# A change to a kernel

A Trainium2 kernel in Tile for eight cores. Each change is traced through the code before it is run; then its result is given, and at the end why.

## The inputs

From the reference program:

~~~python
D_MODEL = 2048
BATCH = 1
SEQ = 256
DEPTH = 1
CHUNK = 64
Q_BLOCK = 128
MIX_WIDTH = D_MODEL
MLA_HEADS = 8
MLA_Q_RANK = 512
MLA_KV_RANK = 256
MLA_NOPE_DIM = 128
MLA_ROPE_DIM = 64
MLA_V_DIM = 128
FOX_HEADS = 8
FOX_HEAD_DIM = 128
D_FF = 5632
MACARON_WEIGHT = 0.5
ROPE_THETA = 10000.0
EPS = 1e-6
N_MOD = 9
FOX_WIDTH = FOX_HEADS * FOX_HEAD_DIM
IN_SIZES = (MLA_Q_RANK, MLA_KV_RANK, MLA_ROPE_DIM, FOX_WIDTH, FOX_WIDTH, FOX_WIDTH, FOX_HEADS)
IN_WIDTH = sum(IN_SIZES)
IN_OFFSETS = tuple(int(v) for v in np.cumsum(IN_SIZES)[:-1])
kernel_name = "hybrid_mla_fox_macaron_adaln_block"
_drawn_inputs = setup_float32
def setup_float32(seed: int = 0) -> dict:
    key = jax.random.key(0)
    ks = jax.random.split(key, 32)
    f32 = jnp.float32
    L, D = DEPTH, D_MODEL
    def w(k, shape, fan_in, mult=1.0):
        return jax.random.normal(k, shape, f32) * (mult * fan_in ** -0.5)
    def gain(k, dim):
        return 1.0 + 0.05 * jax.random.normal(k, (L, dim), f32)
    return {
        "x": jax.random.normal(ks[0], (BATCH, SEQ, D), f32),
        "c": jax.random.normal(ks[1], (BATCH, D), f32),
        "w_ada": w(ks[2], (L, D, N_MOD * D), D, 0.5),
        "b_ada": 0.02 * jax.random.normal(ks[3], (L, N_MOD * D), f32),
        "g_ffn1_pre": gain(ks[4], D),
        "g_ffn1_post": gain(ks[5], D),
        "w1_gate": w(ks[6], (L, D, D_FF), D),
        "w1_up": w(ks[7], (L, D, D_FF), D),
        "w1_down": w(ks[8], (L, D_FF, D), D_FF),
        "g_mix_pre": gain(ks[9], D),
        "g_mix_post": gain(ks[10], D),
        "w_in": w(ks[11], (L, D, IN_WIDTH), D),
        "b_forget": jax.random.uniform(ks[12], (L, FOX_HEADS), f32, 1.0, 4.0),
        "g_q_a": gain(ks[13], MLA_Q_RANK),
        "w_uq": w(ks[14], (L, MLA_Q_RANK, MLA_HEADS * (MLA_NOPE_DIM + MLA_ROPE_DIM)), MLA_Q_RANK),
        "g_kv_a": gain(ks[15], MLA_KV_RANK),
        "w_ukv": w(ks[16], (L, MLA_KV_RANK, MLA_HEADS * (MLA_NOPE_DIM + MLA_V_DIM)), MLA_KV_RANK),
        "w_o": w(ks[17], (L, MIX_WIDTH, D), MIX_WIDTH),
        "g_ffn2_pre": gain(ks[18], D),
        "g_ffn2_post": gain(ks[19], D),
        "w2_gate": w(ks[20], (L, D, D_FF), D),
        "w2_up": w(ks[21], (L, D, D_FF), D),
        "w2_down": w(ks[22], (L, D_FF, D), D_FF),
    }
def setup_float32(seed=0):
    import zlib
    import numpy as np
    out = dict(_drawn_inputs(seed))
    spreads = {}
    factors = {'g_ffn1_pre': 5.306,
     'g_ffn1_post': 6.992,
     'g_mix_pre': 3.447,
     'g_mix_post': 3.882,
     'g_q_a': 8.0,
     'g_kv_a': 6.447,
     'g_ffn2_pre': 5.647,
     'g_ffn2_post': 8.0}
    for name, (base, spread) in spreads.items():
        noise = np.random.default_rng([zlib.crc32(name.encode()), seed]).standard_normal(out[name].shape)
        drawn = base * np.exp(spread * noise) if base else spread * noise
        out[name] = __import__('jax').numpy.asarray(drawn.astype(out[name].dtype))
    for name, factor in factors.items():
        out[name] = (out[name] * factor).astype(out[name].dtype)
    return out
def setup_inputs():
    return {k: jnp.asarray(v).astype(jnp.bfloat16) for k, v in setup_float32(0).items()}
~~~

## The kernel

This version passes the check below. Parts that the changes do not touch are left out, as marked.

~~~python
import math
import numpy as np
import ml_dtypes
import concourse.bass as bass
from concourse import mybir
F32 = mybir.dt.float32
BF = mybir.dt.bfloat16
FH = mybir.dt.float16
AF = mybir.ActivationFunctionType
OP = mybir.AluOpType
AX = mybir.AxisListType
P = 128
D = 2048
# ... lines 14 to 20 stand in the diff
    spec = {}
    for n in ("w1_gate", "w1_up", "w2_gate", "w2_up"):
        spec[n] = (None, None, a)
    for n in ("w1_down", "w2_down"):
        spec[n] = (None, a, None)
    return spec
def _consts():
    i = np.arange(P)
    ident = np.eye(P)
    chunk = np.where((i[None, :] // 64) <= (i[:, None] // 64), 0.0, NEG)
    causal = np.where(i[None, :] <= i[:, None], 0.0, NEG)
    cb = np.concatenate([ident, chunk, causal], axis=1).astype(ml_dtypes.bfloat16)
    s = -math.sqrt(128.0)
    tri = np.where(i[:, None] <= i[None, :], s, 0.0)
    u = np.concatenate([tri, np.full((P, P), s)], axis=1)
    half = 32
    inv = (np.float32(10000.0) ** (-np.arange(half, dtype=np.float32) / np.float32(half))).astype(np.float32)
    ang = np.arange(256, dtype=np.float32)[:, None] * inv[None, :]
    cos, sin = np.cos(ang).T, np.sin(ang).T
    c64 = np.concatenate([cos, cos], 0)
    s64 = np.concatenate([-sin, sin], 0)
# ... lines 42 to 47 stand in the diff
    G = [list(range(8))]
    cbn, cfn = _consts()
    cb_d = nc.inline_tensor(cbn, name="cb")
    cf_d = nc.inline_tensor(cfn, name="cf")
    import contextlib
    with contextlib.ExitStack() as st:
        sb = st.enter_context(tc.sbuf_pool(name="sb", bufs=1))
        wk = st.enter_context(tc.sbuf_pool(name="wk", bufs=2))
        wad = st.enter_context(tc.sbuf_pool(name="wad", bufs=6))
        w1p = st.enter_context(tc.sbuf_pool(name="w1p", bufs=1))
        pg = st.enter_context(tc.psum_pool(name="pg", bufs=3))
        py = st.enter_context(tc.psum_pool(name="py", bufs=2))
        ps = st.enter_context(tc.psum_pool(name="ps", bufs=3))
        def T(shape, dt, name):
            return sb.tile(shape, dt, name=name, tag=name)
        def W(shape, dt, name):
            return wk.tile(shape, dt, name=name, tag=name)
        def V(shape, dt, name):
            return w1p.tile(shape, dt, name=name, tag=name)
# ... lines 67 to 74 left out
            nc.scalar.activation(e[0:n, :], g, AF.Exp, scale=-1.0)
            nc.scalar.activation(e[0:n, :], e[0:n, :], AF.Ln, bias=1.0)
            nc.scalar.activation(e[0:n, :], e[0:n, :], AF.Exp, scale=-1.0)
            nc.vector.tensor_mul(e[0:n, :], e[0:n, :], g)
            nc.vector.tensor_mul(o, e[0:n, :], u)
# ... lines 80 to 92 stand in the diff
        def gather(dst, src, pattern):
            s = next(semi)
            i = cc.remote_dma_broadcast_einops(dst, src, remote_sem=s, repeat=pattern)
            cc.wait_inc(s, i, acquire=[dst])
        heavy = []
# ... lines 98 to 110 stand in the diff
        ident = cb[:, 0:P]
        identh_t = T([P, P], FH, "identh")
        nc.vector.tensor_copy(out=identh_t[:], in_=ident)
        identh = identh_t[:]
        chunkm = cb[:, P:2 * P]
        causalm = cb[:, 2 * P:3 * P]
        onesb_t = T([P, P], BF, "onesb")
        nc.vector.memset(onesb_t[:], 1.0)
        onesb = onesb_t[:]
        o256 = T([P, P], BF, "o256")
        nc.vector.memset(o256[:], 1.0 / 256)
        o512 = T([P, P], BF, "o512")
        nc.vector.memset(o512[:], 1.0 / 512)
        onesf_t = T([P, P], F32, "onesf")
        nc.vector.memset(onesf_t[:], 1.0)
        onesf = onesf_t[:]
# ... lines 127 to 132 stand in the diff
        for a in range(2):
            load(x_tok[a][:], ins["x"][0, a * P:(a + 1) * P, :])
        pid = nc.sync.partition_id()
        pidv = nc.vector.partition_id()
        for n, name in enumerate(names):
            nc.gpsimd.dma_start(out=par[16 + n * 16:32 + n * 16, :], in_=ins[name][0, :].rearrange("(k p) -> k p", p=P))
        def load_ada(j):
            tt = []
            for h in range(2):
                t = wad.tile([P, 8, 256], BF, name="wada", tag="wada")
                tt.append(t)
                for e in range(2):
                    r0 = h * 1024 + e * 512
                    src = ins["w_ada"][0, r0:r0 + 512, bass.ds(pid * 256 + j * D, 256)]
                    load(t[:, e * 4:(e + 1) * 4, :], src.rearrange("(k p) c -> p k c", p=P))
            return tt
        wa = {0: load_ada(0), 1: load_ada(1)}
        nc.sync.dma_start(out=bown[:].rearrange("j c p -> j (c p)"), in_=bv[:, bass.ds(pid * 256, 256)])
        wA = T([P, KD, 768], BF, "wA")
        wB = T([P, KD, 640], BF, "wB")
        wd = T([P, 6, D], BF, "wd")
        nc.gpsimd.memset(wd[64:128, 2, :], 0.0)
        hT = [T([P, 6, P], FH, f"hT{a}") for a in range(2)]
        for a in range(2):
            nc.gpsimd.memset(hT[a][64:128, 2, :], 0.0)
        def load_gu(pre, nm, c0, n, t, off, kp):
            src = ins[f"{pre}_{nm}"][0, :, c0:c0 + n].rearrange("(k p) c -> p k c", p=P)
            for k in range(0, KD, kp):
                load(t[:, k:k + kp, off:off + n], src[:, k:k + kp, :])
        def load_d(pre, g):
            c = slice(g * 512, (g + 1) * 512)
            src = ins[f"{pre}_down"]
            load(wd[:, 0:2, c], src[0, 0:256, c].rearrange("(f p) c -> p f c", p=P))
# ... lines 166 to 185 stand in the diff
        ce = T([P, 16], F32, "ce")
        nc.scalar.activation(ce[:], pT_ps[:, 0:16], AF.Exp, scale=-1.0)
        nc.vector.tensor_scalar(out=ce[:], in0=ce[:], scalar1=1.0, scalar2=None, op0=OP.add)
        nc.vector.reciprocal(out=ce[:], in_=ce[:])
        nc.vector.tensor_mul(cond[:], ce[:], pT_ps[:, 0:16])
        pT2 = ps.tile([P, 112], BF, name="pT2", tag="ps")
        nc.tensor.transpose(pT2[:, :], par[:, :], ident[0:112, 0:112])
# ... lines 193 to 195 left out
        def load_bias():
            bT = ps.tile([P, 2, 10], BF, name="bT", tag="ps")
            for c in range(2):
                nc.tensor.transpose(bT[:, c, 0:9], bown[:, c, :], ident[0:9, 0:9])
            nc.vector.tensor_copy(out=badaT[:].rearrange("p j c -> p c j"), in_=bT[:, :, 0:9])
        rope2 = cf[:, :]
        modown = {}
        def modvec(j):
            i = [i for i, v in enumerate(vsets) if j in v][0]
            if i not in modown:
                modown[i] = W([P, 2 * len(vsets[i])], F32, f"modown{i}")
            n = vsets[i].index(j)
            pm = ps.tile([P, 2], F32, name="pm", tag="ps")
            for c in range(2):
                for k in range(KD):
                    nc.tensor.matmul(pm[:, c:c + 1], lhsT=wa[j][k // 8][:, k % 8, c * P:(c + 1) * P],
                                     rhs=cond[:, k:k + 1], start=(k == 0), stop=(k == KD - 1))
# ... lines 213 to 215 left out
        def modsend(i):
            gather(modall[i][:], modown[i][:], "R p f -> S p R f")
        def mods(i):
            for j in vsets[i]:
                modvec(j)
            modsend(i)
        def mvec(j):
            for i, vs in enumerate(vsets):
                if j in vs:
                    n = vs.index(j)
                    return modall[i][:, :, 2 * n:2 * n + 2]
        def gain(i):
            return gains[:, i, :].rearrange("p (r c) -> p r c", c=2)
        def make_B(j_sc, gi, name):
            t = T([P, 8, 2], F32, name)
            nc.vector.scalar_tensor_tensor(out=t[:], in0=mvec(j_sc), scalar=1.0, in1=gain(gi), op0=OP.add, op1=OP.mult)
            return t[:].rearrange("p r c -> p (r c)")
        def make_A(j, gi, wgt, name):
            t = T([P, 8, 2], F32, name)
            nc.vector.scalar_tensor_tensor(out=t[:], in0=mvec(j), scalar=float(wgt), in1=gain(gi), op0=OP.mult, op1=OP.mult)
            return t[:].rearrange("p r c -> p (r c)")
        def make_S(j, name):
            t = T([P, 8, 2], F32, name)
            nc.vector.tensor_copy(out=t[:], in_=mvec(j))
            return t[:].rearrange("p r c -> p (r c)")
        xnT = [T([P, KD, P], FH, f"xnT{a}") for a in range(2)]
        h1 = xnT
        dgs = []
        for a in range(2):
            ss = W([P, 1], F32, "ss")
            junk = xnT[a][:].rearrange("p k t -> p (k t)").bitcast(BF)
            nc.scalar.activation(junk, x_tok[a][:], AF.Square, accum_out=ss[:])
            rs = W([P, 1], F32, "rs")
            rsqrt(rs[:], ss[:], 1.0 / D)
            dg = W([P, P], FH, "dg")
            nc.vector.tensor_scalar(out=dg[:], in0=ident, scalar1=rs[:], scalar2=None, op0=OP.mult)
            dgs.append(dg)
# ... lines 253 to 269 left out
        def own_xx():
            for a in range(2):
                sq = w1p.tile([P, 1, KD, 16], BF, name="xsq", tag="s3")
                nc.scalar.activation(sq[:, 0, :, :], xT[a][:], AF.Square)
                pst = colsums(sq[:], 1)
                nc.vector.tensor_copy(out=xx[a][:], in_=pst[:, 0, :])
        def warm(n):
            t = py.tile([P, 4, P], F32, name="warm", tag="yp")
            for _ in range(n):
                nc.tensor.matmul(t[:].rearrange("p a b -> p (a b)"), lhsT=ident, rhs=x_tok[0][:, 0:512], start=True, stop=True)
# ... lines 280 to 299 left out
        def gate_up(f, hk, a):
            t = pg.tile([P, 2, P], F32, name="gu", tag="gu")
            gu_mm(f, hk, t, 0)
            gu_mm(f, hk, t, 1)
            gu_act(f, a, t)
        def gate_up_split(f, hk, a):
            t = pg.tile([P, 2, P], F32, name="gu", tag="gu")
# ... lines 307 to 311 left out
        def gate_up2(hkf):
            tt = [pg.tile([P, 4, P], F32, name="gu2", tag="gu") for _ in range(2)]
            for a in range(2):
                for f in range(2):
                    gu_mm(f, hkf(a), tt[f][:, 2 * a:2 * a + 2, :], 0)
            for f in range(2):
                for a in range(2):
                    gu_mm(f, hkf(a), tt[f][:, 2 * a:2 * a + 2, :], 1)
                for a in range(2):
                    gu_act(f, a, tt[f][:, 2 * a:2 * a + 2, :])
        def gu_mm(f, hk, t, w):
            def mm(u, lf):
                for k in range(KD):
                    nc.tensor.matmul(t[:, u, :], lhsT=lf(k), rhs=hk(k), start=(k == 0), stop=(k == KD - 1))
            if f < 2:
                if w == 0:
                    mm(0, lambda k: wA[:, k, f * P:(f + 1) * P])
                else:
                    mm(1, lambda k: wB[:, k, f * P:(f + 1) * P])
            elif f == 2:
                if w == 0:
                    mm(0, lambda k: wA[:, k, 256:384])
            elif w == 0:
                mm(1, lambda k: wA[:, k, f * P:(f + 1) * P])
            else:
                mm(0, lambda k: wB[:, k, (f - 1) * P:f * P])
# ... lines 338 to 342 left out
        def proj_out(i, a, terms, fill=None, evac=None, step=2):
            ysend = wk.tile([P, 8, KD, 16], FH, name="ysend", tag="big4")
            for g in range(4):
                t = py.tile([P, 4, P], F32, name="yp", tag="yp")
                for jj in range(4):
                    dk = g * 4 + jj
                    for n, (lf, rhs) in enumerate(terms):
                        nc.tensor.matmul(t[:, jj, :], lhsT=lf(dk), rhs=rhs, start=(n == 0), stop=(n == len(terms) - 1))
                src = t[:].rearrange("p k (s t) -> p k s t", s=8)
                dst = ysend[:, :, g * 4:(g + 1) * 4, :].rearrange("p s k t -> p k s t")
                (evac or (nc.scalar.copy if g % 2 == 0 else nc.vector.tensor_copy))(out=dst, in_=src)
                if g % step == step - 1:
                    k0, k1 = (g + 1 - step) * 4, (g + 1) * 4
                    s = next(semi)
                    o = yrecv[i][a][:, :, k0 * 16:k1 * 16]
                    inc = cc.remote_dma_broadcast_einops(o, ysend[:, :, k0:k1, :].rearrange("p s k t -> p s (k t)"),
                                                         remote_sem=s, rearrange="R p S f -> S p R f")
                    cc.wait_inc(s, inc, acquire=[o])
                if fill:
                    fill(g)
            return yrecv[i][a]
        def go(g, n=1):
            for _ in range(n):
                next(g, None)
        def reduce_dve(yr):
            y = w1p.tile([P, KD, 16], F32, name="ysum", tag="xb")
            nc.vector.tensor_reduce(out=y[:].rearrange("p k t -> p (k t)"), in_=yr[:].rearrange("p r f -> p f r"),
                                    axis=AX.X, op=OP.add)
            return y
        def reduce(yr):
            yp = ps.tile([P, KD, 16], F32, name="ysum", tag="ps")
# ... lines 374 to 378 left out
        def bk(v):
            return v.unsqueeze(2).to_broadcast([P, KD, 16])
        def bt(v):
            return v.unsqueeze(1).to_broadcast([P, KD, 16])
        def colsums(sq, n):
            pst = ps.tile([P, n, 16], F32, name="pst", tag="ps")
            for k in range(KD):
                nc.tensor.matmul(pst[:], lhsT=onesb, rhs=sq[:, :, k, :], start=(k == 0), stop=(k == KD - 1))
            return pst
        def exchange(yr, a, A, B, S, i, after=None, dve=False):
            x, x2 = xT[a], xx[a]
            y = reduce_dve(yr) if dve else reduce(yr)
            s3 = V([P, 3, KD, 16], BF, "s3")
            t = V([P, KD, 16], F32, "yA")
            nc.scalar.activation(s3[:, 0, :, :], y[:], AF.Square)
            nc.vector.tensor_mul(t[:], y[:], bk(A))
            nc.scalar.activation(s3[:, 2, :, :], t[:], AF.Square)
            nc.vector.tensor_mul(s3[:, 1, :, :], x[:], t[:])
# ... lines 397 to 402 stand in the diff
            r = W([P, 16], F32, "r")
            rsqrt(r[:], pst[:, 0, :], 1.0 / D)
            u = W([P, 16], F32, "u")
            nc.vector.tensor_mul(u[:], pst[:, 2, :], r[:])
            nc.vector.scalar_tensor_tensor(out=u[:], in0=pst[:, 1, :], scalar=2.0, in1=u[:], op0=OP.mult, op1=OP.add)
            nc.vector.tensor_mul(u[:], u[:], r[:])
            nc.vector.tensor_add(x2[:], u[:], x2[:])
            r2 = W([P, 16], F32, "r2")
            rsqrt(r2[:], x2[:], 1.0 / D)
            nc.vector.tensor_mul(tb[:], tb[:], bt(r[:]))
            nc.vector.tensor_add(xb[:], xb[:], tb[:])
            nc.vector.tensor_mul(xb[:], xb[:], bt(r2[:]))
            ho = W([P, KD, 16], FH, "ho")
            last = nc.vector.tensor_add(ho[:], xb[:], bk(S() if callable(S) else S))
            gather(hall[i][a][:], ho[:].rearrange("p k t -> p (k t)"), "R p f -> S p R f")
            with tc.issue_after(last.ins):
                nc.vector.tensor_mul(t[:], t[:], bt(r[:]))
                nc.vector.tensor_add(x[:], x[:], t[:])
            if after:
                after(last.ins)
            yield
        def hk_of(i, a):
            v = hall[i][a][:].rearrange("p r (k t) -> p r k t", t=16)
            return lambda k: v[:, :, k, :]
# ... lines 427 to 510 stand in the diff
        def softmax_p(S, n, scale):
            w = n * P
            mx = W([P, 1], F32, "mx")
            nc.vector.reduce_max(out=mx[:], in_=S[:, 0:w], axis=AX.X)
            nm = W([P, 1], F32, "nm")
            nc.vector.tensor_scalar(out=nm[:], in0=mx[:], scalar1=-scale, scalar2=None, op0=OP.mult)
            pr = V([P, 256], F32, "pr")
            sm = W([P, 1], F32, "sm")
            nc.scalar.activation(pr[:, 0:w], S[:, 0:w], AF.Exp, bias=nm[:], scale=scale, accum_out=sm[:])
            rc = W([P, 1], F32, "rc")
            nc.vector.reciprocal(out=rc[:], in_=sm[:])
            pb = W([P, 256], FH, "pb")
            nc.vector.tensor_scalar(out=pb[:, 0:w], in0=pr[:, 0:w], scalar1=rc[:], scalar2=None, op0=OP.mult)
            return pb
        def attend(pb, n, vs):
            pt = ps.tile([P, 2, P], FH, name="pt", tag="ps")
            for b in range(n):
                nc.tensor.transpose(pt[:, b, :], pb[:, b * P:(b + 1) * P], identh)
            pT = V([P, 2, P], FH, "pT")
            nc.vector.tensor_copy(out=pT[:, 0:n, :], in_=pt[:, 0:n, :])
            po = ps.tile([P, P], F32, name="po", tag="ps")
            for b in range(n):
                nc.tensor.matmul(po[:], lhsT=vs[b], rhs=pT[:, b, :], start=(b == 0), stop=(b == n - 1))
            oT = W([P, P], FH, "oT")
            nc.scalar.copy(out=oT[:], in_=po[:])
            return oT
        def mixer_half(a):
            hk = hk_of(0, a)
            def projT(c0, n):
                t = pg.tile([P, 2, P], F32, name="gu", tag="gu")
                for k in range(KD):
                    nc.tensor.matmul(t[0:n, 0, :], lhsT=wi[:, k, c0:c0 + n], rhs=hk(k), start=(k == 0), stop=(k == KD - 1))
                return t
# ... lines 544 to 557 stand in the diff
            nc.vector.tensor_copy(out=vT[:], in_=t[:, 0, :])
            tv = ps.tile([P, P], FH, name="tv", tag="ps")
            nc.tensor.transpose(tv[:], vT[:], identh)
            v = T([P, P], FH, f"vf{a}")
            nc.vector.tensor_copy(out=v[:], in_=tv[:])
            vf.append(v)
            yield
            az = V([P, P], F32, "az")
            nc.scalar.activation(az[f96, :], z[f96, :], AF.Abs)
            nc.scalar.activation(az[f96, :], az[f96, :], AF.Exp, scale=-1.0)
            nc.scalar.activation(az[f96, :], az[f96, :], AF.Ln, bias=1.0)
            nc.vector.scalar_tensor_tensor(out=z[f96, :], in0=z[f96, :], scalar=0.0, in1=az[f96, :], op0=OP.min, op1=OP.subtract)
            nc.vector.tensor_scalar(out=z[f96, :], in0=z[f96, :], scalar1=-math.sqrt(128.0), scalar2=None, op0=OP.mult)
            ncum = T([P, P], F32, f"ncum{a}")
            nc.vector.tensor_tensor_scan(out=ncum[f96, :], data0=onesf[f96, :], data1=z[f96, :],
                                         initial=0.0 if a == 0 else nrow[0][f96, P - 1:P], op0=OP.mult, op1=OP.add)
            nrow.append(ncum)
            t = projT(128, 128)
            qf = V([P, P], FH, "qf")
            nc.scalar.copy(out=qf[:], in_=t[:, 0, :])
            yield
            t = projT(256, 128)
            kf = T([P, P], FH, f"kf{a}")
            nc.vector.tensor_copy(out=kf[:], in_=t[:, 0, :])
            kfT.append(kf)
            S = ps.tile([P, 256], F32, name="S", tag="ps")
            for b in range(a + 1):
                o = S[:, b * P:(b + 1) * P]
                nc.tensor.matmul(o, lhsT=qf[:], rhs=kfT[b][:], start=True, stop=False)
                if b == a:
                    nc.tensor.matmul(o, lhsT=ident, rhs=causalm, start=False, stop=False)
# ... lines 589 to 614 stand in the diff
            nc.vector.tensor_mul(rr[:], rope2[:, a * P:(a + 1) * P], r[:, P:2 * P])
            k_ = T([P, P], FH, f"kn{a}")
            nc.vector.tensor_mul(k_[:], t[:, 0, :], r[:, 0:P])
            kn.append(k_)
            v_ = T([P, P], FH, f"vm{a}")
            nc.scalar.activation(v_[:], t[:, 1, :], AF.Copy, scale=r[:, 2 * P:2 * P + 1])
            vm.append(v_)
            qm = V([P, P], FH, "qm")
            nc.vector.tensor_mul(qm[:], tq[:, 0, :], r[:, P:2 * P])
            rt = V([P, P], F32, "rt")
# ... lines 625 to 638 stand in the diff
            yield
            S = ps.tile([P, 256], F32, name="S", tag="ps")
            for b in range(a + 1):
                o = S[:, b * P:(b + 1) * P]
                nc.tensor.matmul(o, lhsT=qm[:], rhs=kn[b][:], start=True, stop=False)
                if b == a:
                    nc.tensor.matmul(o, lhsT=ident, rhs=chunkm, start=False, stop=False)
                nc.tensor.matmul(o, lhsT=qr[:], rhs=kr[b][:], start=False, stop=True)
            pbM = softmax_p(S, a + 1, SCM)
            yield
            oM = attend(pbM, a + 1, [t[:] for t in vm])
            yield
            yr2[a] = proj_out(1, a, [((lambda dk: wo[:, 0, dk * P:(dk + 1) * P]), oM[:]),
                                     ((lambda dk: wo[:, 1, dk * P:(dk + 1) * P]), oF[:])])
# ... lines 653 to 687 stand in the diff
            sq = V([P, 3, KD, 16], BF, "s3")
            yA = V([P, KD, 16], F32, "yA")
            if parts == 2:
                ys = reduce_dve(yr)
                nc.scalar.activation(sq[:, 0, :, :], ys[:], AF.Square)
                nc.vector.tensor_mul(yA[:], ys[:], bk(A3))
            else:
                ys = ps.tile([P, KD, 16], F32, name="ysum", tag="ps")
            pst = ps.tile([P, 16], F32, name="pst", tag="ps")
            for h in range(parts):
                c = slice(h * kp, (h + 1) * kp)
                if parts > 2:
                    for r in range(8):
                        nc.tensor.matmul(ys[:, c, :].rearrange("p k t -> p (k t)"), lhsT=identh,
                                         rhs=yr[:, r, h * kp * 16:(h + 1) * kp * 16], start=(r == 0), stop=(r == 7))
                    nc.scalar.activation(sq[:, 0, c, :], ys[:, c, :], AF.Square)
                    nc.vector.tensor_mul(yA[:, c, :], ys[:, c, :], A3[:, c].unsqueeze(2).to_broadcast([P, kp, 16]))
            for k in range(KD):
                nc.tensor.matmul(pst[:], lhsT=onesb, rhs=sq[:, 0, k, :], start=(k == 0), stop=(k == KD - 1))
            r = W([P, 16], F32, "r")
            rsqrt(r[:], pst[:], 1.0 / D)
            yield
            xf = W([P, KD, 16], BF, "xf")
            ob = sb.tile([16, KD, P], BF, name="ob", tag="xo")
            for g in range(2):
                c = slice(g * 8, (g + 1) * 8)
                nc.vector.tensor_mul(yA[:, c, :], yA[:, c, :], r[:].unsqueeze(1).to_broadcast([P, 8, 16]))
                nc.vector.tensor_add(xf[:, c, :], yA[:, c, :], xT[a][:, c, :])
                tp = ps.tile([16, 8, P], BF, name="tpf", tag="ps")
                for kk in range(8):
                    nc.tensor.transpose(tp[:, kk, :], xf[:, g * 8 + kk, :], ident)
                if g == 0:
                    nc.scalar.copy(out=ob[:, c, :], in_=tp[:])
                else:
                    nc.vector.tensor_copy(out=ob[:, c, :], in_=tp[:])
                cols = slice(g * 1024, (g + 1) * 1024)
                gather(fin[:, a, cols], ob[:, c, :].rearrange("t k p -> t (k p)"), "R t f -> S (R t) f")
                nc.sync.dma_start(out=out[0, a * P:(a + 1) * P, cols], in_=fin[:, a, cols])
            yield
        gate_up(4, hk_of(1, 0), 0)
# ... lines 728 to 734 stand in the diff
        fA = final(yr, 0, 2)
        gate_up(3, hk_of(1, 1), 1)
        go(fA)
        gate_up(4, hk_of(1, 1), 1)
        go(fA)
        gate_up(5, hk_of(1, 1), 1)
        fB = final(down(2, 1, step=1), 1, 4)
        go(fB, 2)
~~~

## The check

Each version is built for the chip and then run in the instruction-level simulator with its race detector on. The run must end, and the outputs must be finite and agree with the reference within bounds. A version can fail by a data race, a semaphore race, a deadlock, NaN or inf, wrong values, a read of memory that it has not written, or a refusal by the build. The simulator fills memory that was never written with NaN and refuses most reads of bytes that still belong to an earlier tile. Tile gives a tile its slot at its first write; tiles of one tag take their slots in the order in which the code first writes them, while other ready work may be reordered; a deadlock over slots is found when the kernel is built. The race detector takes semaphore waits and drains, with what follows from them, as order. Queue order serves between TensorE's matmuls and transposes, except in the row-tile case below; on another engine it does not order a compute instruction's write after an earlier compute instruction's read, whatever the distance. It also counts as data races, when nothing orders them, two engines on one PSUM bank and 32-partition quadrant, reads included; two matmuls from different row tiles of one tiling mode into one bank and quadrant; and two Pool instructions in which different Q7 cores both read or both write the same 16 partitions, the cores being counted from each operand's start partition. A wait on an engine's compute instruction covers its earlier compute instructions. Most reads of SBUF or PSUM bytes last written under another tensor's name are refused, padding included.

## Change 1, to the kernel above

~~~diff
--- before.py
+++ after.py
@@ -14,7 +14,7 @@
 KD = 16
 NF = 6
 EPS = 1e-6
-WINDOW = 4
+AHEAD = 2.35
 NEG = -1e30
 def input_shard_spec():
     a = ("core_a", "core_b", "hbm")
@@ -42,6 +42,12 @@
     t2 = np.concatenate([c64, s64], 0)
     cf = t2.astype(np.float32)
     return cb, cf
+def _sel():
+    e = np.zeros((104, P))
+    for i in range(64):
+        e[40 + i, i] = 1.0
+        e[40 + (i + 32) % 64, 64 + i] = 1.0
+    return e.astype(np.float16)
 def kernel(tc, ins, outs):
     nc = tc.nc
     out = outs[0]
@@ -80,13 +86,12 @@
         st.enter_context(tc.manual_schedule(engines={mybir.EngineType.PE, mybir.EngineType.SP}))
         yrecv = [[T([P, 8, 256], FH, f"yrecv{i}{a}") for a in range(2)] for i in range(2)]
         hall = [[T([P, 8, 256], FH, f"hall{i}{a}") for a in range(2)] for i in range(2)]
-        vsets = [[0, 1], [2, 4], [3], [5, 7, 6], [8]]
+        vsets = [[0, 1], [2, 4], [3], [5], [7, 6], [8]]
         modall = [T([P, 8, len(v) * 2], F32, f"modall{i}") for i, v in enumerate(vsets)]
-        qall = [T([P, 4, 128], FH, f"qall{a}") for a in range(2)]
-        kvall = [T([P, 2, 128], FH, f"kvall{a}") for a in range(2)]
-        peall = [T([64, 128], FH, f"peall{a}") for a in range(2)]
-        shared = [t[:] for l in (*yrecv, *hall) for t in l] + [t[:] for t in (*modall[:4], *qall, *kvall, *peall)]
-        nsem = 4 + 8 + 4 + 2
+        latall = [T([104, 8, P], FH, f"latall{a}") for a in range(2)]
+        wf = T([P, 8, 16], BF, "wf")
+        shared = [t[:] for l in (*yrecv, *hall) for t in l] + [t[:] for t in (*modall[:5], *latall, wf)]
+        nsem = 5 + 8 + 4 + 2 + 1
         ccst = st.enter_context(contextlib.ExitStack())
         cc = ccst.enter_context(tc.collective(replica_groups=G, shared_outs=shared, sems=nsem))
         semi = iter(cc.sems)
@@ -98,13 +103,19 @@
         gates = []
         def load(dst, src):
             i = nc.sync.dma_start(out=dst, in_=src)
-            if len(heavy) >= WINDOW:
-                tc.add_manual_dep(i.ins, heavy[-WINDOW].ins.name,
-                                  mybir.DependencyInfo(mybir.DependencyClass.Sync, mybir.DependencyReason.DATA), reason="window")
+            n = 2 * int(np.prod(dst.shape))
+            us = 0.06 + n * max(1.0, 512 / (2 * dst.shape[-1])) / 360e3
+            acc = 0.0
+            for j, t in reversed(heavy):
+                if acc >= AHEAD:
+                    tc.add_manual_dep(i.ins, j.ins.name,
+                                      mybir.DependencyInfo(mybir.DependencyClass.Sync, mybir.DependencyReason.DATA), reason="window")
+                    break
+                acc += t
             for gi in gates:
                 tc.add_manual_dep(i.ins, gi.name, mybir.DependencyInfo(mybir.DependencyClass.Sync, mybir.DependencyReason.DATA), reason="gate")
             gates.clear()
-            heavy.append(i)
+            heavy.append((i, us))
             return i
         cb = T([P, 3 * P], BF, "cb")
         nc.scalar.dma_start(out=cb[:], in_=cb_d[:, :])
@@ -127,6 +138,8 @@
         par = T([112, P], BF, "par")
         names = ["g_ffn1_pre", "g_ffn1_post", "g_mix_pre", "g_mix_post", "g_ffn2_pre", "g_ffn2_post"]
         nc.scalar.dma_start(out=par[0:16, :], in_=ins["c"][0, :].rearrange("(k p) -> k p", p=P))
+        glr = T([8, 104], BF, "glr")
+        nc.vector.memset(glr[:], 0.0)
         bown = T([9, 2, P], BF, "bown")
         bv = ins["b_ada"][0, :].rearrange("(j x) -> j x", j=9)
         x_tok = [wk.tile([P, D], BF, name="xtok", tag="big4") for a in range(2)]
@@ -166,20 +179,28 @@
             load(wd[0:64, 2, c], src[0, 256:320, c])
             load(wd[:, 3:5, c], src[0, 320:576, c].rearrange("(f p) c -> p f c", p=P))
             load(wd[:, 5, c], src[0, 576:704, c])
-        def load_ffn(pre, extra={}):
-            parts = [("gate", 0, 320, wA, 0, 4), ("up", 0, 256, wB, 0, 4), ("up", 256, 448, wA, 320, 2), ("gate", 320, 384, wB, 256, 2)]
-            for n, pt in enumerate(parts):
+        def load_ffn(pre, ada=()):
+            for pt in (("gate", 0, 320, wA, 0, 4), ("up", 0, 256, wB, 0, 4), ("up", 256, 448, wA, 320, 2), ("gate", 320, 384, wB, 256, 2)):
                 load_gu(pre, *pt)
-                if n in extra:
-                    extra[n]()
             for g in range(4):
                 load_d(pre, g)
+            for j in ada:
+                wa[j] = load_ada(j)
         xo = T([32, D], BF, "xo")
         for a in range(2):
             nc.sync.dma_start(out=xo[a * 16:(a + 1) * 16, :], in_=ins["x"][0, bass.ds(pid * 16 + a * P, 16), :])
+        wfo = T([P, 2, 8], BF, "wfo")
+        nc.sync.dma_start(out=wfo[:], in_=ins["w_in"][0, bass.ds(pid * 256, 256), 3904:3912].rearrange("(k p) c -> p k c", p=P))
+        bf_ = T([1, 2], BF, "bf_")
+        nc.sync.dma_start(out=bf_[0:1, 0:1], in_=ins["b_forget"][0:1, bass.ds(pid, 1)])
+        gq, gkv = ins["g_q_a"], ins["g_kv_a"]
+        nc.sync.dma_start(out=glr[0:4, :], in_=gq[0, 0:416].rearrange("(s p) -> s p", p=104))
+        nc.sync.dma_start(out=glr[4:5, 0:96], in_=gq[0:1, 416:512])
+        nc.sync.dma_start(out=glr[4:5, 96:104], in_=gkv[0:1, 0:8])
+        nc.sync.dma_start(out=glr[5:7, :], in_=gkv[0, 8:216].rearrange("(s p) -> s p", p=104))
+        nc.sync.dma_start(out=glr[7:8, 0:40], in_=gkv[0:1, 216:256])
         cf = T([P, 2 * P], F32, "cf")
         nc.sync.dma_start(out=cf[:], in_=cf_d[:, :])
-        load_ffn("w1")
         pT_ps = ps.tile([P, 112], BF, name="pT_ps", tag="ps")
         nc.tensor.transpose(pT_ps[:, 0:16], par[0:16, :], ident[0:16, 0:16])
         cond = T([P, 16], FH, "cond")
@@ -397,6 +418,7 @@
             yield
             pst = colsums(s3, 3)
             xb = V([P, KD, 16], F32, "xb")
+            B = B() if callable(B) else B
             nc.vector.tensor_mul(xb[:], x[:], bk(B))
             tb = V([P, KD, 16], F32, "tb")
             nc.vector.tensor_mul(tb[:], t[:], bk(B))
@@ -427,84 +449,97 @@
         def down(i, a, fill=None, evac=None, step=2):
             return proj_out(i, a, [((lambda dk, f=f: wd[:, f, dk * P:(dk + 1) * P]), hT[a][:, f, :]) for f in range(6)], fill, evac, step)
         wi = T([P, KD, 512], BF, "wi")
-        wf = T([P, KD, 8], BF, "wf")
         w_in = ins["w_in"]
-        def ld_in(c0, off, n):
+        QS = [(s, slice(0, 96 if s == 4 else 104)) for s in range(5)]
+        KVS = [(4, slice(96, 104)), (5, slice(0, 104)), (6, slice(0, 104)), (7, slice(0, 40))]
+        sel = T([104, P], FH, "sel")
+        sel_d = nc.inline_tensor(_sel(), name="seld")
+        nc.sync.dma_start(out=sel[:], in_=sel_d[:, :])
+        nc.gpsimd.memset(wi[:, :, 105:128], 0.0)
+        gl = T([104, 8], F32, "gl")
+        def ld_in(c0, off, n, kp):
             src = w_in[0, :, off].rearrange("(k p) c -> p k c", p=P)
-            kp = 4 if n == 128 else 8 if n == 64 else 16
             for k in range(0, KD, kp):
                 load(wi[:, k:k + kp, c0:c0 + n], src[:, k:k + kp, :])
-        def load_mixer():
-            nc.gpsimd.memset(wi[:, :, 105:128], 0.0)
-            ld_in(0, bass.ds(pid * 64, 64), 64)
-            ld_in(64, bass.ds(pid * 32 + 512, 32), 32)
-            ld_in(97, bass.ds(pid * 8 + 768, 8), 8)
-            nc.sync.dma_start(out=wf[:], in_=w_in[0, :, 3904:3912].rearrange("(k p) c -> p k c", p=P))
-            wraw = wad.tile([P, 8, 256], BF, name="wraw", tag="wada")
-            v = ins["w_uq"][0].rearrange("(p j) c -> p j c", j=4)
-            nc.sync.dma_start(out=wraw[:, 0:4, 0:192], in_=v[:, :, bass.ds(pid * 192, 192)])
-            nc.sync.dma_start(out=wraw[:, 0:4, 192:224], in_=v[:, :, bass.ds(pid * 192 + 160, 32)])
-            nc.sync.dma_start(out=wraw[:, 0:4, 224:256], in_=v[:, :, bass.ds(pid * 192 + 128, 32)])
-            v = ins["w_ukv"][0].rearrange("(p j) c -> p j c", j=2)
-            nc.sync.dma_start(out=wraw[:, 4:6, :], in_=v[:, :, bass.ds(pid * 256, 256)])
-            wuq = T([P, 4, 256], FH, "wuq")
-            wkv = T([P, 2, 256], FH, "wkv")
-            gq = T([P, 4], BF, "gq")
-            nc.sync.dma_start(out=gq[:], in_=ins["g_q_a"][0, :].rearrange("(p j) -> p j", j=4))
-            gkv = T([P, 2], BF, "gkv")
-            nc.sync.dma_start(out=gkv[:], in_=ins["g_kv_a"][0, :].rearrange("(p j) -> p j", j=2))
-            bf_ = T([P, 2], BF, "bf_")
-            nc.sync.dma_start(out=bf_[96:97, 0:1], in_=ins["b_forget"][0:1, bass.ds(pid, 1)])
-            for n in (2, 0, 1):
-                ld_in(128 + n * 128, bass.ds(pid * 128 + 832 + n * 1024, 128), 128)
-            wo = T([P, 2, D], BF, "wo")
-            def load_wo():
-              for n in range(2):
+        def load_lat():
+            ld_in(1, bass.ds(pid * 104, 104), 104, 8)
+        def load_fox(n):
+            ld_in(128 + n * 128, bass.ds(pid * 128 + 832 + n * 1024, 128), 128, 4)
+        wraw_t = []
+        def load_up():
+            wraw = wad.tile([P, 2048], BF, name="wraw", tag="wada")
+            wq = wraw[:, 0:960].rearrange("p (s c) -> p s c", c=192)
+            wk_ = wraw[:, 960:1984].rearrange("p (s c) -> p s c", c=256)
+            v = ins["w_uq"][0, :, bass.ds(pid * 192, 192)]
+            nc.sync.dma_start(out=wq[0:104, 0:4, :], in_=v[0:416].rearrange("(s p) c -> p s c", p=104))
+            nc.sync.dma_start(out=wq[0:96, 4, :], in_=v[416:512])
+            v = ins["w_ukv"][0, :, bass.ds(pid * 256, 256)]
+            nc.sync.dma_start(out=wk_[96:104, 0, :], in_=v[0:8])
+            nc.sync.dma_start(out=wk_[0:104, 1:3, :], in_=v[8:216].rearrange("(s p) c -> p s c", p=104))
+            nc.sync.dma_start(out=wk_[0:40, 3, :], in_=v[216:256])
+            wraw_t.extend([wq, wk_])
+        wo = T([P, 2, D], BF, "wo")
+        def load_wo():
+            for n in range(2):
                 for c in range(0, D, 1024):
                     load(wo[:, n, c:c + 1024], ins["w_o"][0, bass.ds(pid * 128 + n * 1024, 128), c:c + 1024])
-            gqf = T([P, 6], F32, "gqf")
-            bsel = T([P, 1], F32, "bsel")
-            def prep(after):
-                with tc.issue_after(after):
-                    nc.vector.tensor_copy(out=wi[:, :, 96:97], in_=wf[:, :, bass.ds(pidv, 1)])
-                    nc.vector.tensor_copy(out=bsel[96:97, :], in_=bf_[96:97, 0:1])
-                    nc.vector.tensor_copy(out=gqf[:, 0:4], in_=gq[:])
-                    nc.vector.tensor_copy(out=gqf[:, 4:6], in_=gkv[:])
-                    for j in range(4):
-                        nc.vector.tensor_scalar(out=wuq[:, j, :], in0=wraw[:, j, :], scalar1=gqf[:, j:j + 1], scalar2=None, op0=OP.mult)
-                    for j in range(2):
-                        nc.vector.tensor_scalar(out=wkv[:, j, :], in0=wraw[:, 4 + j, :], scalar1=gqf[:, 4 + j:5 + j], scalar2=None, op0=OP.mult)
-            return wuq, wkv, wo, bsel, prep, load_wo
+        wuqt = []
+        wkv = T([104, 4, 256], FH, "wkv")
+        bsel = T([1, 1], F32, "bsel")
+        def prep():
+            wq, wk_ = wraw_t
+            wuq = sb.tile([104, 5, 256], FH, name="wuq", tag="xnT0")
+            wuqt.append(wuq)
+            for s, rs in QS:
+                nc.vector.tensor_scalar(out=wuq[rs, s, 0:192], in0=wq[rs, s, :], scalar1=gl[rs, s:s + 1], scalar2=None, op0=OP.mult)
+            for rs, ss in ((slice(0, 104), slice(0, 4)), (slice(0, 96), slice(4, 5))):
+                nc.vector.tensor_copy(out=wuq[rs, ss, 192:224], in_=wuq[rs, ss, 160:192])
+                nc.vector.tensor_copy(out=wuq[rs, ss, 224:256], in_=wuq[rs, ss, 128:160])
+            for s, rs in KVS:
+                nc.vector.tensor_scalar(out=wkv[rs, s - 4, :], in0=wk_[rs, s - 4, :], scalar1=gl[rs, s:s + 1], scalar2=None, op0=OP.mult)
+        def prep_f():
+            gather(wf[:], wfo[:].rearrange("p k c -> p (k c)"), "R p f -> S p R f")
+            v = wf[:].rearrange("p r (k c) -> p (r k) c", c=8)
+            nc.vector.tensor_copy(out=wi[:, :, 0:1], in_=v[:, :, bass.ds(pidv, 1)])
+            nc.vector.tensor_copy(out=bsel[:], in_=bf_[0:1, 0:1])
+            tg = ps.tile([104, 8], BF, name="tg", tag="ps")
+            nc.tensor.transpose(tg[:], glr[:], ident[0:8, 0:8])
+            nc.vector.tensor_copy(out=gl[:], in_=tg[:])
         def h1k(a):
             return lambda k: h1[a][:, k, :]
-        gate_up2(h1k)
-        for j in (2, 4, 3):
-            wa[j] = load_ada(j)
-        wuq, wkv, wo, bsel, prep, load_wo = load_mixer()
-        gate_up(2, h1k(0), 0)
-        gate_up(2, h1k(1), 1)
-        for f in (3, 4, 5):
-            gate_up(f, h1k(0), 0)
+        load_ffn("w1", (2, 4))
+        load_up()
+        wa[3] = load_ada(3)
+        load_lat()
+        for n in (2, 0, 1):
+            load_fox(n)
+        wa[5] = load_ada(5)
+        load_wo()
+        wa[7] = load_ada(7)
+        wa[6] = load_ada(6)
+        H = [h1k(0), h1k(1)]
+        for a in range(2):
+            for f in range(2):
+                gate_up(f, H[a], a)
+        for f in range(2, 6):
+            gate_up(f, H[0], 0)
         own_xx()
-        gate_up(3, h1k(1), 1)
+        prep_f()
+        gate_up(2, H[1], 1)
         yrA = down(0, 0)
-        gate_up(4, h1k(1), 1)
+        prep()
+        gate_up(3, H[1], 1)
         modvec(2)
+        gate_up(4, H[1], 1)
         modvec(4)
         modsend(1)
-        gate_up(5, h1k(1), 1)
+        A1, B2 = make_A(2, 1, 0.5, "A1"), make_B(4, 2, "B2")
+        exA = exchange(yrA, 0, A1, B2, lambda: S2, 0)
+        gate_up(5, H[1], 1)
         modvec(3)
         modsend(2)
-        A1, B2, S2 = make_A(2, 1, 0.5, "A1"), make_B(4, 2, "B2"), make_S(3, "S2")
-        exA = exchange(yrA, 0, A1, B2, S2, 0, prep)
+        S2 = make_S(3, "S2")
         go(exA)
-        yrB = down(0, 1, lambda g: go(exA) if g == 0 else None, evac=nc.scalar.copy)
-        load_wo()
-        exB = exchange(yrB, 1, A1, B2, S2, 0)
-        for j in (5, 7, 6):
-            wa[j] = load_ada(j)
-        load_ffn("w2")
-        wa[8] = load_ada(8)
         kfT, vf, kn, kr, vm, lgf, nrow = [], [], [], [], [], [], []
         SCM = 1.0 / math.sqrt(192.0)
         SCF = 1.0 / math.sqrt(128.0)
@@ -544,14 +579,10 @@
             t = projT(0, 128)
             lat = V([105, P], FH, "lat")
             nc.vector.tensor_copy(out=lat[:], in_=t[0:105, 0, :])
-            f96 = slice(96, 97)
+            f96 = slice(0, 1)
             z = V([P, P], F32, "z")
             nc.vector.tensor_scalar(out=z[f96, :], in0=t[f96, 0, :], scalar1=bsel[f96, :], scalar2=None, op0=OP.add)
-            s = next(semi)
-            inc = cc.remote_dma_broadcast_einops(qall[a][:], lat[0:64, :], remote_sem=s, repeat="R (i j) f -> S (R i) j f", sizes={"j": 4})
-            inc += cc.remote_dma_broadcast_einops(kvall[a][:], lat[64:96, :], remote_sem=s, repeat="R (i j) f -> S (R i) j f", sizes={"j": 2})
-            inc += cc.remote_dma_broadcast_einops(peall[a][:], lat[97:105, :], remote_sem=s, repeat="R p f -> S (R p) f")
-            cc.wait_inc(s, inc, acquire=[qall[a][:], kvall[a][:], peall[a][:]])
+            gather(latall[a][:], lat[1:105, :], "R p f -> S p R f")
             yield
             t = projT(384, 128)
             vT = V([P, P], FH, "vT")
@@ -589,26 +620,28 @@
                 nc.tensor.matmul(o, lhsT=onesf[f96, :], rhs=nrow[b][f96, :], start=False, stop=True)
             pbF = softmax_p(S, a + 1, SCF)
             yield
-            sk = V([P, 2, P], BF, "lsq2")
-            nc.scalar.activation(sk[:], kvall[a][:], AF.Square)
-            sq = V([P, 4, P], BF, "lsq4")
-            nc.vector.tensor_mul(sq[:], qall[a][:], qall[a][:])
-            t = pg.tile([P, 2, P], F32, name="pkv", tag="gu")
+            L = latall[a]
+            wuq = wuqt[0]
+            sq = V([104, 8, P], BF, "lsq")
+            nc.scalar.activation(sq[:, 4:8, :], L[:, 4:8, :], AF.Square)
+            nc.vector.tensor_mul(sq[:, 0:4, :], L[:, 0:4, :], L[:, 0:4, :])
+            t = pg.tile([P, 3, P], F32, name="pkv", tag="gu")
             tq = pg.tile([P, 2, P], F32, name="pq", tag="gu")
             pst = ps.tile([P, 2 * P + 1], F32, name="plat", tag="ps")
-            for j in range(2):
-                nc.tensor.matmul(t[:, 0, :], lhsT=wkv[:, j, 0:P], rhs=kvall[a][:, j, :], start=(j == 0), stop=(j == 1))
-            for j in range(2):
-                nc.tensor.matmul(t[:, 1, :], lhsT=kvall[a][:, j, :], rhs=wkv[:, j, P:2 * P], start=(j == 0), stop=(j == 1))
-            for j in range(2):
-                nc.tensor.matmul(pst[:, 0:P], lhsT=o256[:], rhs=sk[:, j, :], start=(j == 0), stop=(j == 1))
-            for j in range(2):
-                nc.tensor.matmul(pst[:, 2 * P:2 * P + 1], lhsT=sk[:, j, :], rhs=o256[:, 0:1], start=(j == 0), stop=(j == 1))
-            for j in range(4):
-                nc.tensor.matmul(pst[:, P:2 * P], lhsT=o512[:], rhs=sq[:, j, :], start=(j == 0), stop=(j == 3))
+            nc.tensor.matmul(t[:, 2, :], lhsT=sel[:], rhs=L[:, 7, :], start=True, stop=True)
+            for s, rs in KVS:
+                nc.tensor.matmul(t[:, 0, :], lhsT=wkv[rs, s - 4, 0:P], rhs=L[rs, s, :], start=(s == 4), stop=(s == 7))
+            for s, rs in KVS:
+                nc.tensor.matmul(t[:, 1, :], lhsT=L[rs, s, :], rhs=wkv[rs, s - 4, P:2 * P], start=(s == 4), stop=(s == 7))
             for u in range(2):
-                for j in range(4):
-                    nc.tensor.matmul(tq[:, u, :], lhsT=wuq[:, j, u * P:(u + 1) * P], rhs=qall[a][:, j, :], start=(j == 0), stop=(j == 3))
+                for s, rs in QS:
+                    nc.tensor.matmul(tq[:, u, :], lhsT=wuq[rs, s, u * P:(u + 1) * P], rhs=L[rs, s, :], start=(s == 0), stop=(s == 4))
+            for s, rs in KVS:
+                nc.tensor.matmul(pst[:, 0:P], lhsT=o256[rs, :], rhs=sq[rs, s, :], start=(s == 4), stop=(s == 7))
+            for s, rs in KVS:
+                nc.tensor.matmul(pst[:, 2 * P:2 * P + 1], lhsT=sq[rs, s, :], rhs=o256[rs, 0:1], start=(s == 4), stop=(s == 7))
+            for s, rs in QS:
+                nc.tensor.matmul(pst[:, P:2 * P], lhsT=o512[rs, :], rhs=sq[rs, s, :], start=(s == 0), stop=(s == 4))
             r = V([P, 2 * P + 1], F32, "lr")
             rsqrt(r[:], pst[:], 1.0)
             rr = V([P, P], F32, "rr")
@@ -625,14 +658,10 @@
             nc.vector.tensor_mul(rt[:], tq[:, 1, :], rr[:])
             qr = V([64, P], FH, "qr")
             nc.vector.tensor_add(qr[:], rt[0:64, :], rt[64:128, :])
-            k1 = w1p.tile([64, P], F32, name="k1", tag="rr")
-            nc.vector.tensor_mul(k1[:], peall[a][:], rope2[0:64, a * P:(a + 1) * P])
-            k2 = w1p.tile([64, P], F32, name="k2", tag="az")
-            for h in range(2):
-                src = slice(32 - h * 32, 64 - h * 32)
-                nc.vector.tensor_mul(k2[h * 32:h * 32 + 32, :], peall[a][src, :], rope2[64 + h * 32:96 + h * 32, a * P:(a + 1) * P])
+            k1 = w1p.tile([P, P], F32, name="k1", tag="az")
+            nc.vector.tensor_mul(k1[:], t[:, 2, :], rope2[:, a * P:(a + 1) * P])
             kr_ = T([64, P], FH, f"kr{a}")
-            nc.vector.tensor_add(kr_[:], k1[:], k2[:])
+            nc.vector.tensor_add(kr_[:], k1[0:64, :], k1[64:128, :])
             kr.append(kr_)
             yield
             oF = attend(pbF, a + 1, [t[:] for t in vf])
@@ -653,35 +682,45 @@
             yield
         yr2 = [None, None]
         mA, mB = mixer_half(0), mixer_half(1)
-        go(mA, 5)
-        go(mA, 2)
+        def fillB(g):
+            if g == 0:
+                go(exA)
+            if g == 2:
+                go(mA)
+        yrB = down(0, 1, fillB, evac=nc.scalar.copy)
+        load_ffn("w2")
+        wa[8] = load_ada(8)
+        exB = exchange(yrB, 1, A1, B2, S2, 0)
+        go(mA, 3)
         go(exB)
         go(mA, 2)
         go(exB)
+        go(mA, 3)
         modvec(5)
+        modsend(3)
+        A2 = make_A(5, 3, 1.0, "A2")
+        ex2A = exchange(yr2[0], 0, A2, lambda: B3, lambda: S3, 1)
+        go(mB, 4)
+        go(ex2A)
         modvec(7)
         modvec(6)
-        modsend(3)
-        A2, B3, S3 = make_A(5, 3, 1.0, "A2"), make_B(7, 4, "B3"), make_S(6, "S3")
-        ex2A = exchange(yr2[0], 0, A2, B3, S3, 1)
+        modsend(4)
+        B3, S3 = make_B(7, 4, "B3"), make_S(6, "S3")
         go(ex2A)
+        go(mB, 2)
+        go(mB, 3)
         warm(2)
-        go(ex2A)
-        go(mB, 5)
-        warm(2)
+        ex2B = exchange(yr2[1], 1, A2, B3, S3, 1)
         gate_up(0, hk_of(1, 0), 0)
-        go(mB, 2)
         gate_up(1, hk_of(1, 0), 0)
-        go(mB, 2)
-        ex2B = exchange(yr2[1], 1, A2, B3, S3, 1, dve=True)
+        go(ex2B)
         gate_up(2, hk_of(1, 0), 0)
+        go(ex2B)
         gate_up(3, hk_of(1, 0), 0)
-        go(ex2B)
-        go(ex2B)
         ccst.close()
         yrecv.append([sb.tile([P, 8, 256], FH, name=f"yr2{a}", tag=f"yrecv0{a}") for a in range(2)])
         fin = sb.tile([P, 2, D], BF, name="fin", tag="wi")
-        cc = ccst.enter_context(tc.collective(replica_groups=G, shared_outs=[fin[:], modall[4][:]] + [t[:] for t in yrecv[2]], sems=11))
+        cc = ccst.enter_context(tc.collective(replica_groups=G, shared_outs=[fin[:], modall[5][:]] + [t[:] for t in yrecv[2]], sems=11))
         semi = iter(cc.sems)
         def final(yr, a, parts):
             kp = KD // parts
@@ -728,7 +767,7 @@
         gate_up(5, hk_of(1, 0), 0)
         gate_up(0, hk_of(1, 1), 1)
         yr = down(2, 0)
-        mods(4)
+        mods(5)
         A3 = make_A(8, 5, 0.5, "A3")
         gate_up(1, hk_of(1, 1), 1)
         gate_up(2, hk_of(1, 1), 1)
~~~

### Trace

1. Hunks in order.
   - `WINDOW` becomes `AHEAD`; `load` picks its older DMA by estimated microseconds.
   - `_sel()` is new.
   - `vsets` goes from five to six groups. `qall/kvall/peall` become `latall` [104,8,128]; `wf` becomes a gathered [128,8,16]; `nsem` changes.
   - `glr`, `wfo`, `bf_` [1,2] are added; `load_ffn` moves.
   - `B` may be a callable.
   - The mixer weights are repacked: `wi` column 0 is the forget gate and 1..104 the latents. `wraw` is one `wada` tile; `wuq` takes tag `xnT0`.
   - PE order changes, with `prep`, `prep_f` and `fillB`.
   - Mixer: `f96` is partition 0, one gather, and matmuls over `QS` and `KVS`.
   - `k1` takes tag `az`; the second half is rescheduled; `modall[5]` and `mods(5)`.

2. `load`: `heavy` now holds `(i, us)` and the loop unpacks `j, t`. On the first load the list is empty, so no edge is made. Later loads depend only on earlier SP DMAs, so no backward edge arises.

3. Semaphores. First collective: modsend 0..4 is 5, four `proj_out` at step 2 are 8, four `hall` gathers, two `latall`, one `wf`: 20. `nsem` = 5+8+4+2+1 = 20. Second: mods(5) 1, down 2, down at step 1 4, `final` 2×2 = 4: 11, as declared. Each increment has its own `next(semi)` and `wait_inc`.

4. Layout. Core r computes columns 104r..104r+103, and `"R p f -> S p R f"` puts column 104r+p at `L[p, r]`.
   - s=0..3 is q. At s=4, columns 416..519, p 0..95 is q and p 96..103 is kv 0..7. s=5 is kv 8..111 and s=6 kv 112..215. At s=7, p 0..39 is kv 216..255 and p 40..103 is rope.
   - `QS`, `KVS`, the `glr` rows and the `wraw` loads use the same cuts: `wk_[96:104, 0]` from v[0:8], `wk_[0:40, 3]` from v[216:256].
   - `_sel` gives row i as rope i and row 64+i as rope (i+32)%64. `k1` multiplies by [cos,cos,-sin,sin] and adds the halves, which is the old k1+k2. Its zero rows meet only written, finite kv.

5. Is anything read unwritten?
   - `wi`: 105..127 by memset, 1..104 by `load_lat`, 0 by `prep_f`, 128..511 by `load_fox`; all are in code before `go(mA)`.
   - `wf[p, r, k*8+c]` is w_in row r*256+k*128+p, and `(r k)` gives chunk 2r+k, correct.
   - `wuq`: 0:192 by scaling, 192:256 by copies over the same rows. The matmuls read s=4 only on 0:96. `wkv` is read only on `KVS` rows.
   - `glr` is zeroed before its DMAs, so the [8,104] transpose reads written bytes. `bsel`, `z` and `ncum` live on partition 0, which `f96` names throughout.
   Every read has its writer.

6. Does `wuq` on `xnT0` overwrite h1? 104 partitions × 2560 bytes fit 4096. The readers of `xnT[0]` are gate_up f=0..5 with `H[0]`, all before `prep()`; later only `H[1]` runs. The release wait covers it.

7. `wada`, six slots, SP in code order. j0, j1 take 1-4; j2 takes 5,6; j4 takes j0's; `wraw` and j3's first half j1's. j3's second half waits for modvec(2). SP stops there: does PE need a later SP load before modvec(2)? Before it come gate_up, `own_xx` (xo), `prep_f` (wfo, glr), down(0,0) (`wd`) and `prep` (wraw), all loaded earlier, as is `sel`. j5, j7 and j6 wait for slots that modvec(2), (4), (3) and `prep` free; `fillB` needs `wi`, loaded before j5. j8 waits for modvec(5), which needs nothing after j8. No cycle, provided j0 and j1 are consumed in the left-out lines that hold the first mods.

8. Generators. Mixer yields: lat, v, qf, pbF, kr, oF, pbM, oM, yr2 = 9. mA gets 1+3+2+3 = 9 before `exchange(yr2[0])`; mB gets 4+2+3 = 9 before `exchange(yr2[1])`. Exchange has two yields. `lambda: S2` is called in the second part, at `fillB` g==0, after `S2` is made; `fillB` starts mA at g==2, after hall[0][0] is gathered. `B3` and `S3` exist before the second `go(ex2A)`. Tags s3, yA, xb, tb are not used between an exchange's parts. The bindings hold.

9. `warm(2)` now reads `x_tok[0]` after mB's `proj_out`, so `big4` has one free slot for one more ysend. Each ysend is freed by its sends, which wait on no later PE work; the slot recycles serially.

10. PSUM. `pkv` is 3×512 = 1536 bytes, one bank; `plat` 1028 bytes. Groups in a bank run one after another, each closed before the next `start`. The Trainium skill's PSUM page says `first_mm` clears bits, not data, so finished `t[:, 2, :]` stays.
   Do `KVS` matmuls collide across row tiles? Rows are 8 at 96, 104 at 0, 104 at 0, 40 at 0. Taking the smallest of 32, 64 and 128 rows that holds each, the modes are 32, 128, 128, 64. At a group's end, 40 rows at 0 are followed by 8 rows at 96 in one bank: different row tiles, but of different modes. The check counts different row tiles of one tiling mode; within the tiles `pkv` and `plat` the 32-row mode sees only row 96, the 64-row mode only row 0. `QS` is always 128-row. In `S`, the one-row term moves from 96 to 0, alone in its mode. No counted pair is found, though this is the closest place.

11. Operands. fp16 pairs with fp16 (`wkv`, `L`, `sel`, `wuq`), bf16 with bf16 (`o256`, `sq`). The 96:104 vector scaling has all operands starting at 96. `k1` has one PSUM input. The `kr_` add has two SBUF inputs in quadrants 0 and 2, as `qr` has, and Tile adds its waits. Low-rank `wi` loads land 2 bytes in, aligned for bf16.

12. Space: roughly 8.2 KiB removed (qall, kvall, peall, wuq, old wkv, lsq2, lsq4) and 8.7 KiB added (latall, new wkv, lsq, glr, sel); growth is about half a KiB, and the total cannot be formed.

13. Weighing. No certain fault was found. The riskiest access is the 8-row matmul at partition 96 beside 40- and 104-row ones in one bank, closed by `KVS` never placing two row tiles of one mode there. Next come the SP stalls on `wada`, closed by code order. A pass is forecast, with remaining risk in bank rules and space.

Verdict before the run: it passes the check (chance of passing: 75 in 100).

### Result

The version passed the check.

## Why change 1 passed

A near version deadlocked:

~~~text
concourse.bass_interp.DeadlockException: Deadlock detected!
Tile xsq_893 (needed by I-894, InstActivation from kernel.py::294) is waiting for a slot of tag 's3' of pool 'w1p' (bufs=1); all of that tag's slots are held by xsq_873.
Tile wada_492 (needed by I-493, InstDMACopy from kernel.py::105) is waiting for a slot of tag 'wada' (without tag= or offset=, a tile's tag is its name) of pool 'wad' (bufs=6); all of that tag's slots are held by wada_471, wada_474, wada_477, wada_480, wada_489, wraw_483.
If the tiles on a line above must be live at the same time, raise bufs= for their tag or give some of them another tag.
[cut]
~~~

From that version to this one:

~~~diff
--- before.py
+++ after.py
@@ -518,6 +518,4 @@
         wa[7] = load_ada(7)
         wa[6] = load_ada(6)
-        load_ffn("w2")
-        wa[8] = load_ada(8)
         H = [h1k(0), h1k(1)]
         for a in range(2):
@@ -691,4 +689,6 @@
                 go(mA)
         yrB = down(0, 1, fillB, evac=nc.scalar.copy)
+        load_ffn("w2")
+        wa[8] = load_ada(8)
         exB = exchange(yrB, 1, A1, B2, S2, 0)
         go(mA, 3)
~~~

The easiest place to break is SP's in-order stream against PE's. `wad` has six slots. After j2, j4 and `wraw`, the second half of `wa[3] = load_ada(3)` must wait until a holder is freed, by `prep` (`wraw`) or by modvec(2) (j2), and SP stops there. So nothing PE runs before the first of these may depend on a later SP load.

`load_ffn("w2")` rewrites `wA`, `wB` and `wd`. In this version it stands after `yrB = down(0, 1, fillB, evac=nc.scalar.copy)`, the last w1 reader, so the first-layer gate_up calls and both downs depend only on earlier loads.

The near version put it before `H = [h1k(0), h1k(1)]`. There the first gate_up would read tiles last written by w2 loads queued behind the stalled load, while modvec(2), and the transpose that `prep` needs for `gl`, stand behind gate_up on PE. The message fits: `wada_492` waits while `wada_471`, 474 (j2), 477, 480 (j4), `wraw_483` and 489 (first half of j3) hold all six slots, which makes 492 j3's second half. The `xsq` wait on `s3` fits too: `xsq_873` needs colsums on PE behind the stuck gate_up. Tile orders a read after the last write in code order; the message shows the two slot waits, and the reads that close the cycle follow from the diff. Had it built, those gate_ups would likely have used w2 weights (not run).

On a chip. No chip run of this version is shown, and a pass in the simulator leaves that open.

The trace in hindsight. The forecast was right. Step 7 looked at the right wait: the message names j3's second half and the six holders. But "j3's second half waits for modvec(2)" names only one release: the message says that all slots are held, so any of them would serve, and `prep`, earlier in the code, frees `wraw`. The slot order that the step gives from there on is not shown. It listed what PE needs first, but left unsaid that `load_ffn("w2")` stands after the last w1 reader. Step 12 is false: "8.2 KiB removed" is 8192 bytes, 8.0 KiB, for the tiles it lists, and "8.7 KiB added" is 4096+2048+2048+208+256 = 8656 bytes, about 8.5 KiB; growth stays about half a KiB. Step 10 rests on an assumed rounding to 32, 64 or 128 rows, and step 7 on left-out lines for the first mods. The result settles the space doubt, the bank doubt as far as the detector goes, and the slot doubt.

To carry over. When weight loads that overwrite a reused buffer are moved on an in-order DMA queue, check that they stand after the buffer's last old reader in code, and that no matmul ahead of a slot's release needs a load queued behind that slot's wait.
